# A change to a kernel

A Trainium2 kernel in raw Bass. Each change is traced through the code before it is run; then its result is given, and at the end why.

## The inputs

From the reference program:

~~~python
D_MODEL = 1024
BATCH = 1
SEQ = 256
DEPTH = 2
GRID_W = 64
CTX_LEN = 256
HEAD_DIM = 64
AXIS_DIM = HEAD_DIM // 2
ROPE_THETA = 10000.0
EPS = 1e-6
Q_BLOCK = 128
N_MOD = 6
GLA_HEADS = 4
GLA_DK = 64
GLA_DV = 128
GLA_GATE_RANK = 16
GLA_GATE_NORM = 16.0
GLA_CHUNK = 64
ATT_HEADS = 8
ATT_KV_HEADS = 2
SWA_HEADS = 16
SWA_KV_HEADS = 2
SWA_WINDOW = 128
MOE_GROUPS = 4
MOE_EXPERTS_PER_GROUP = 4
MOE_TOPK = 2
D_EXPERT = 256
EVEN_WIDTHS = (GLA_HEADS * GLA_DK, GLA_HEADS * GLA_DK, GLA_HEADS * GLA_DV, GLA_HEADS * GLA_DV,
               2 * GLA_GATE_RANK, ATT_HEADS * HEAD_DIM, ATT_KV_HEADS * HEAD_DIM, ATT_KV_HEADS * HEAD_DIM)
EVEN_IN = sum(EVEN_WIDTHS)
EVEN_MIX = GLA_HEADS * GLA_DV + ATT_HEADS * HEAD_DIM
ODD_Q = SWA_HEADS * HEAD_DIM
ODD_KV = SWA_KV_HEADS * HEAD_DIM
ODD_IN = ODD_Q + 2 * ODD_KV
ODD_MIX = ODD_Q
N_EVEN = (DEPTH + 1) // 2
N_ODD = DEPTH // 2
DEPTH_2 = 4
N_MIXERS = 4
RMS_EPS = 1e-6
NEG_INF = -1e30
TINY = 1e-30
A_HEADS = D_MODEL // HEAD_DIM
def setup_inputs(seed=0):
    out = dict(first_inputs(seed))
    for name, value in second_inputs(seed + 1).items():
        if name != "x":
            out[name + "_2"] = value
    return out
def setup_inputs(seed=0):
    import zlib
    import numpy as np
    out = dict(_drawn_inputs(seed))
    spreads = {}
    factors = {'norm_mix': 2.797,
     'gla_gate_b': 2.914,
     'gla_out_norm': 5.802,
     'att_q_norm': 8.0,
     'att_k_norm': 8.0,
     'swa_sink': 8.0,
     'swa_q_norm': 8.0,
     'swa_k_norm': 8.0,
     'router_group_b': 55.698,
     'router_expert_b': 18.489,
     'a_cmp_pos_k_2': 14.43,
     'b_sub_gain_2': 29.808,
     'norm_ffn': 3.551,
     'norm_post_2': 4.157}
    for name, (base, spread) in spreads.items():
        noise = np.random.default_rng([zlib.crc32(name.encode()), seed]).standard_normal(out[name].shape)
        drawn = base * np.exp(spread * noise) if base else spread * noise
        out[name] = jnp.asarray(drawn.astype(out[name].dtype))
    for name, factor in factors.items():
        out[name] = (out[name] * factor).astype(out[name].dtype)
    return out
~~~

## The kernel

This version passes the check below. Parts that the changes do not touch are left out, as marked.

~~~python
from contextlib import ExitStack
import numpy as np
import concourse.bass as bass
from concourse import mybir
F32 = mybir.dt.float32
F32R = mybir.dt.float32r
U32 = mybir.dt.uint32
ACT = mybir.ActivationFunctionType
ALU = mybir.AluOpType
AX = mybir.AxisListType
P = 128
S = 256
D = 1024
KT = D // P
LAT, CTX = 0, 1
NT = 2 * S // P
LT = S // P
HALF = 4 * 512
SLOTS = 3
NEG = -1e30
EPS = 1e-6
TINY = 1e-30
HUGE = 3e38
HD = 64
QSCALE = HD ** -0.5
N_MOD = 6
MOD_STEPS = 2 * N_MOD * D // 512
# ... lines 28 to 34 stand in the diff
LEVELS = [64, 32, 16, 8, 4, 2, 1, 128]
MASKED = [m for m in LEVELS if m < 64]
PLAIN = [n for n, m in enumerate(LEVELS) if m >= 64]
N_MASKS = len(MASKED) * P
NE, NG, EPG = 16, 4, 4
FE = 256
CMP_N, CMP_L, CMP_ST = (S - 32) // 16 + 1, 32, 16
LAMBDA_INIT = 0.8 - 0.6 * float(np.exp(-0.3))
IN_BLOCKS = {2: 7, 3: 8, 4: 7, 5: 8}
GATE_AT = {2: 2560, 3: 3072, 4: 2560, 5: 3072}
HEADS_AFTER = {2: 5, 3: 6, 4: 5, 5: 6}
Q_ROOTS = 2 * NT
DENSE = 4
DENSE_PAIRED = 2
TILES = NE + NT * P * 2 // P - 1
SPARE = TILES - NE
PARTS = ("up0", "up1", "down")
# ... lines 52 to 61 left out
G_TILES = NG + LT * P // P - 1
# ... lines 63 to 89 left out
STREAM, N_LOADS = fields(
    [("mod_early", 2 * MOD_EARLY), ("in0", 9 + 2 * MOD_BETWEEN), ("mod_late", 2 * (MOD_STEPS - MOD_EARLY - MOD_BETWEEN)), ("out0", 4),
# ... lines 92 to 122 left out
    before = (p[:, None] < p[None, :]).astype(np.float32)
# ... lines 124 to 154 left out
def host_layout(a):
# ... lines 156 to 158 left out
    w = mod[:2 * MOD_EARLY]
    in0 = chunks_of(np.concatenate([ev[:, 0:1536], ev[:, 1568:2336]], 1))
    for c in range(2 * MOD_BETWEEN):
        w += [in0[c], mod[2 * MOD_EARLY + c]]
    w += [in0[8]] + mod[2 * MOD_EARLY + 2 * MOD_BETWEEN:]
# ... lines 164 to 236 left out
    def next(self, semaphore, n=1):
        self.count[semaphore.name] = self.count.get(semaphore.name, 0) + n
        self.eng.wait_ge(semaphore, self.count[semaphore.name])
# ... lines 240 to 242 left out
def build_program(nc, d_x, d_ctx, d_w, d_small, d_post, d_const, d_late, d_dilated, d_out, layers=6):
    with ExitStack() as stack:
# ... lines 245 to 252 left out
        bank = [stack.enter_context(nc.psum_tensor(f"bank{i}", [P, 512], F32)) for i in range(8)]
# ... lines 254 to 257 left out
        rows = sb("rows", 2 * D)
# ... lines 259 to 270 left out
        earlier = stack.enter_context(nc.sbuf_tensor("earlier", [P, P], mybir.dt.bfloat16))
# ... lines 272 to 299 left out
        dilated = rows[:, 0:3 * LT * S].rearrange("p (g t k) -> p g t k", g=3, t=LT)
        earlier_keys, later_sum, whole_sum = (rows[:, DILATED[n][0]:DILATED[n][1]] for n in ("earlier_keys", "later_sum", "whole_sum"))
        dilated_q = rows[:, DILATED["dilated_q"][0]:DILATED["dilated_q"][1]]
        gate_rows = rows[:, :].rearrange("p (s n) -> p s n", s=2)
# ... lines 304 to 319 left out
        mod_turned = sem("mod_turned")
        mod_ready = sem("mod_ready")
# ... lines 322 to 346 left out
        pt_full, pt_free, q_full = sem("pt_full"), sem("pt_free"), sem("q_full")
# ... lines 348 to 363 left out
        dve_step = sem("dve_step")
# ... lines 365 to 383 left out
        PT = Banks(bank[0:2], pt_full, pt_free)
# ... lines 385 to 417 left out
        mod_rows_late = mix[:, 0:NT, 768:896]
# ... lines 419 to 421 left out
        X = [ar(4104 + 2048 * b, 2048) for b in range(2)]
        X_carry = hT_flat[:, 2048:4096]
        lrT = rows[:, 0:512]
        att_same = hT_flat[:, 0:2048].rearrange("p (s j h t) -> p s j h t", s=2, j=2, h=4)
        att_other = hT_flat[:, 2048:4096].rearrange("p (s j h t) -> p s j h t", s=2, j=2, h=4)
        kst = rows[:, 0:1024].rearrange("p (d f j k) -> p d f j k", d=2, f=2, j=2)
        state = rows[:, 1024:2048].rearrange("p (d f v) -> p d f v", d=2, f=2)
# ... lines 429 to 452 left out
        pairs = [rows[:, 512 * b:512 * b + 512].rearrange("p (h m) -> p h m", h=4) for b in range(2)]
        vcmp = rows[:, 1024:2048].rearrange("p (h n) -> p h n", h=4)
# ... lines 455 to 518 left out
        def _(act):
# ... lines 520 to 527 left out
            def mod_copy(rows, n=1):
                for _ in range(min(n, MOD_STEPS - mod_copies[0])):
                    mod_copies[0] += 1
                    act.wait_ge(mod_full, mod_copies[0])
                    nc.scalar.activation(rows, mod_bank[:, :].rearrange("p (j n) -> p j n", j=4), ACT.Copy).then_inc(mod_copied, 1)
# ... lines 533 to 569 left out
            def features(T, scale_bias=None, split=None, between=None):
                per = 4 // T
                hT = hT4 if T == 4 else hT2
                for j in range(KT // per):
# ... lines 574 to 587 left out
                    if j == 0 and between:
                        between()
# ... lines 590 to 607 left out
            def projected(blocks, first=None, scale=lambda t: 1.0, after=None, between=None, by_tiles=False):
# ... lines 609 to 611 left out
                for n, (dst, T, w) in enumerate(blocks):
# ... lines 613 to 626 left out
                    if between:
                        between(n)
# ... lines 629 to 644 left out
            def early_rows(T, u):
                if early_row(T, u) is None:
                    return
                what, s, h = early_row(T, u)
                b = PT.filled_bank(act)
                nc.scalar.activation((gate_rows, scale_rows, shift_rows)[what][:, s, h * 512:(h + 1) * 512], b[:, :],
                                     ACT.Copy).then_inc(pt_free, 1)
# ... lines 652 to 655 left out
            def pt_drain(dst, width):
                b = PT.filled_bank(act)
                nc.scalar.activation(dst, b[:, 0:width], ACT.Copy).then_inc(pt_free, 1)
            def pT_pair_out(u, width):
                b = PT.filled_bank(act)
# ... lines 661 to 763 left out
            def modulate(i, which, T, split=None, between=None):
                features(T, lambda k, s: (modA[:, i, which, k, s:s + 1], modT[:, 48 * i + 24 * which + k, s:s + 1]), split, between)
            def first_layer(i):
# ... lines 767 to 775 left out
                if i == 0:
                    mod_copy(mod_rows_early, 1)
                normed(NT - 1)
                if i == 0:
                    mod_copy(mod_rows_early, MOD_EARLY - 1)
                    seen.next(mod_ready)
# ... lines 782 to 784 left out
                if i == 0:
                    projected(columns(zs[0], NT, [512, 512, 512, 512, 256]), STREAM["in0"][0],
                              after=lambda n, t: mod_copy(mod_rows_late, int(t == NT - 1 and n < MOD_BETWEEN)))
# ... lines 788 to 818 left out
                if i == 0:
                    seen.next(mod_ready)
# ... lines 821 to 827 left out
                    sparse_experts()
                    return
                modulate(i, 1, T)
                logits_out(T)
                gate_row_copies(T)
                whole["gates2", i] = A.drains
                route_exps(i)
                chunk_high(STREAM["experts1"][0] + 1)
                grouped_experts()
            def gla():
                for dst, scale in ((qT, QSCALE), (kT, 1.0)):
                    for f in range(2):
                        drain((dst[:, f, :], lambda b: b[:, :], scale, None))
                log_exp()
                for d in range(2):
                    part = X[1][:, 1024 * d:1024 * (d + 1)]
                    seen.next(gate_in)
# ... lines 845 to 854 stand in the diff
                def quads(v):
                    return v.rearrange("p (j h t) -> p j h t", j=2, h=2)
                def near_pairs():
                    for s in range(2):
                        for odd in range(2):
                            b = pair_bank(act, level_fill(0, s, odd))
                            for o in range(2):
                                keys, queries = slice(64 * o, 64 * o + 64), slice(64 - 64 * o, 128 - 64 * o)
                                i = nc.scalar.activation(att_same[keys, s, :, odd::2, queries], quads(b[:, :])[keys, :, :, queries], ACT.Copy)
                            i.then_inc(pairs_free, 1)
                def far_pairs():
                    for s in range(2):
                        for odd in range(2):
                            b = pair_bank(act, level_fill(len(LEVELS) - 1, s, odd))
                            nc.scalar.activation(att_other[:, s, :, odd::2, :], quads(b[:, :]), ACT.Copy).then_inc(pairs_free, 1)
                def carry_keys():
                    for d in range(2):
                        b = CARRY.filled_bank(act)
                        nc.scalar.activation(kst[:, d].rearrange("p f j k -> p (f j k)"), b[:, :], ACT.Copy).then_inc(carry_free, 1)
                def carry_state():
                    for d in range(2):
                        b = CARRY.filled_bank(act)
                        for o in range(2):
                            i = nc.scalar.activation(
                                state[64 * o:64 * o + 64, d].rearrange("p f (o v) -> p f o v", o=2)[:, :, o, :],
                                b[64 * o:64 * o + 64, :].rearrange("p (f o v) -> p f o v", f=2, o=2)[:, :, o, :], ACT.Copy)
                        i.then_inc(carry_free, 1)
                exponent(X[0])
                mod_copy(mod_rows_late, 1)
# ... lines 884 to 902 stand in the diff
                    for v in range(2):
                        drain((ak[:, v * 512:(v + 1) * 512], lambda b: b[:, :], 1.0, None))
                    for s in range(2):
                        keys = 512 if s == 0 else 256
                        n_u = LT * 8
                        for u in range(n_u + 2):
                            if s == 0 and u % 2 == 0:
                                early_rows(NT, u)
                                early_rows(NT, u + 1)
                            if u < n_u:
                                seen.next(max_ready)
                                exp_probs(u, bank[2 + u % 4][:, 0:keys], p_ring[u % 3][:, 0:keys], s * 16 + u).then_inc(probs_ready, 1)
                            if u >= 2:
                                pT_pair_out(u - 2, keys)
                            if s == 1:
                                out_high(0, u, n_u)
                else:
# ... lines 920 to 923 left out
                    for u in range(n_u + 2):
                        if u % 2 == 0:
                            early_rows(LT, u)
                            early_rows(LT, u + 1)
# ... lines 928 to 935 left out
            def second_layer(i):
# ... lines 937 to 945 left out
                def between(n):
# ... lines 947 to 963 left out
                projected(blocks[-2:] + blocks[:-2], STREAM[f"in{i}"][0], lambda t: rstd[:, t:t + 1], between=between, by_tiles=True)
# ... lines 965 to 985 left out
            def sparse():
# ... lines 987 to 1002 left out
                def compressed(u):
                    if u == CMP_GELU:
                        gelu_exp(1)
                    if u == CMP_TURN:
                        for src in range(2):
                            for kt in range(2):
                                b = PT.filled_bank(act)
# ... lines 1010 to 1016 left out
                    if u == CMP_KV:
                        pt_drain(kcmpT[:, :], 60)
                        b = PT.filled_bank(act)
# ... lines 1020 to 1029 left out
                    if u in CMP_OUT:
# ... lines 1031 to 1033 left out
                        whole["cmp", qt] = PT.drains
# ... lines 1035 to 1112 left out
        def _(pe):
# ... lines 1114 to 1138 left out
            def mod_turn(rows):
                n = mod_steps[0] - 1
                pe.wait_ge(mod_copied, n + 1)
                for j in range(4):
                    m = n * 4 + j
                    i = nc.tensor.matmul(mod_turn_bank[:, 2 * m:2 * m + 2], rows[:, j, :], cn("pick"), start=True, stop=True)
                return i
            def mod_half(rows, kh):
                w = chunk().rearrange("p (k n) -> p k n", k=4)
                if kh == 0 and mod_steps[0] not in (0, MOD_EARLY):
                    mod_turn(rows)
# ... lines 1150 to 1158 left out
            def mod_step(rows):
                for kh in range(2):
                    mod_half(rows, kh)
            def mod_early():
                pe.wait_ge(mod_cleared, 1)
                keep_active(bank[7], 8)
                for n in range(MOD_EARLY):
                    if n == MOD_EARLY - 1:
# ... lines 1167 to 1170 left out
                mod_turn(mod_rows_early).then_inc(mod_turned, 1)
            def mod_late(n):
                for _ in range(min(n, MOD_STEPS - mod_steps[0])):
                    mod_step(mod_rows_late)
# ... lines 1175 to 1224 left out
            def project(name, T, blocks, between=None, after_chunk=None, begun=0):
                hT = split_views(name, T)
                low0 = seen.count.get("act_low", 0)
                for n, (tiles, w) in enumerate(blocks, begun):
# ... lines 1229 to 1251 left out
                    if between:
                        between(n)
# ... lines 1254 to 1267 left out
            def early_rows(i, T, u):
                if early_row(T, u) is None:
                    return
                what, s, h = early_row(T, u)
                b = PT.take(pe)
                for j in range(4):
                    k = h * 4 + j
                    v = modA[:, i, 1, k, s:s + 1] if what == 1 else modT[:, 48 * i + (16, None, 24)[what] + k, s:s + 1]
                    m = nc.tensor.matmul(b[:, j * P:(j + 1) * P], v.broadcast_to([P, P]), ident, start=True, stop=True)
                m.then_inc(pt_full, 1)
# ... lines 1278 to 1294 left out
            def attend(n_u, score, turn, weigh, lag_events, lead=2, between=None, paired=False, turned=A, filler=DENSE, last=None,
                       ahead=0):
                pT_at = {}
                for u in range(0, ahead, 2 if paired else 1):
                    score(u)
                for step in range(n_u + lead + 1):
                    if step < n_u and not (paired and step % 2):
                        if between:
                            between(step)
                            if paired:
                                between(step + 1)
                        if step + ahead < n_u:
                            score(step + ahead)
                    if lead <= step < n_u + lead:
                        u = step - lead
                        seen.next(lag_events)
                        b = turned.take(pe)
                        for _ in range(min(filler, DENSE_PAIRED) if paired else filler):
                            nc.tensor.matmul(b[:, :], dense[:, 0:P], dense[:, :], start=True, stop=True)
                        turn(u, b).then_inc(turned.full, 1)
                        pT_at[u] = turned.fills
                    if last and step == n_u + lead:
                        last()
                    if step > lead:
                        turned.drained(pe, pT_at[step - lead - 1])
# ... lines 1320 to 1324 left out
            def gla():
                z = zs[0]
                seen.next(mod_ready)
# ... lines 1328 to 1337 left out
                mod_late(MOD_GATES)
# ... lines 1339 to 1345 left out
                                o = (n * 2 + f) * P
                                i = nc.tensor.matmul(banks[odd][:, o:o + P], left(f)[r, keys], right(f)[r, queries],
                                                     start=True, stop=True)
                                if n == 1 and f == 1:
                                    i.then_inc(pairs_full, 1)
                for s in range(2):
                    at = [slice(s * S + j * P, s * S + (j + 1) * P) for j in range(2)]
                    pair_products([(lambda f: kT[:, f, :], lambda f: qT[:, f, :], sl, sl) for sl in at])
                mod_late(MOD_START)
                tile = [slice(0, P), slice(P, S)]
                def level(n):
                    seen.next(level_ready)
                    if n in PLAIN or n - 1 in PLAIN:
                        G.drained(pe)
                    xl = X[n % 2].rearrange("p (w f s t) -> p w f s t", w=2, f=2, s=2)
                    far = LEVELS[n] == P
                    for s in range(2):
# ... lines 1363 to 1369 stand in the diff
                        for f in range(2):
                            for j in range(2):
# ... lines 1372 to 1378 stand in the diff
                            for j in range(2):
# ... lines 1380 to 1386 stand in the diff
                        for f in range(2):
                            for d in range(2):
                                nc.tensor.matmul(out[j][:, f * 256:(f + 1) * 256], xi[:, 2 + d, f, j * P:(j + 1) * P], state[:, d, f, :],
                                                 start=(f == 0 and d == 0), stop=False, skip_group_check=True)
                    return out
                for n in range(len(LEVELS)):
# ... lines 1393 to 1402 stand in the diff
                        b = out[j] if s == LAT else V.take(pe)
                        for h in range(GLA_H):
                            for js in range(2):
                                a = att_same if js == j else att_other
                                i = nc.tensor.matmul(b[:, h * P:(h + 1) * P], a[:, s, js, h, :],
# ... lines 1408 to 1413 stand in the diff
                if i == 0:
                    z = zs[0]
                    seen.next(heads_ready)
                    head_features(lambda t, f: z[:, t, 1536 + f * P:1536 + (f + 1) * P], 4, NT)
                    head_features(lambda t, f: mix[:, t, 512 + f * P:512 + (f + 1) * P], 2, NT)
                    A.drained(pe)
                    q4 = aq.rearrange("p (f t) -> p f t", f=4)
                    k4 = ak[:, 0:1024].rearrange("p (v t) -> p v t", v=2)
                    for s in range(2):
                        keys = 512 if s == 0 else 256
                        k0 = 0 if s == 0 else S
                        def score(u):
                            banks = [SQ.take(pe) for _ in range(2)]
                            for n in range(2):
                                h, qt = (u + n) % 8, u // 8
                                nc.tensor.matmul(banks[n][:, 0:keys], q4[rows_of(h), h // 2, s * S + qt * P:s * S + (qt + 1) * P],
                                                 k4[rows_of(h), h // 4, k0:512], start=True, stop=True).then_inc(q_full, 1)
                        def weigh(u):
                            h = u % 8
                            if h == 0:
                                out_bank[0] = V.take(pe)
                            for j in range(keys // P):
                                t = k0 // P + j
                                m = nc.tensor.matmul(out_bank[0][:, h * HD:(h + 1) * HD], pT_ring[u % 3][:, j * P:(j + 1) * P],
                                                     z[:, t, 2176 + (h // 4) * HD:2176 + (h // 4 + 1) * HD],
# ... lines 1439 to 1446 stand in the diff
                    head_features(lambda t, f: mix[:, t, f * P:(f + 1) * P], 2, NT)
                    for half in range(2):
                        seen.next(heads_ready)
                        head_features(lambda t, f: q_turned[:, t, (4 * half + f) * P:(4 * half + f + 1) * P], 4, LT)
                    A.drained(pe)
                    q8 = aq.rearrange("p (f t) -> p f t", f=8)
                    k4 = ak[:, 0:1024].rearrange("p (v t) -> p v t", v=2)
                    def score(u):
                        banks = [SQ.take(pe) for _ in range(2)]
                        for n in range(2):
                            h, qt = (u + n) % 16, u // 16
                            nc.tensor.matmul(banks[n][:, :], q8[rows_of(h), h // 2, qt * P:(qt + 1) * P], k4[rows_of(h), h // 8, :],
                                             start=True, stop=True).then_inc(q_full, 1)
                    def weigh(u):
                        h = u % 16
                        if h % 8 == 0:
                            out_bank[0] = V.take(pe)
# ... lines 1464 to 1469 left out
                    attend(LT * 16, score, lambda u, b: turn_blocks(p_ring[u % 3], 4, b), weigh, probs_ready,
                           between=lambda u: early_rows(1, LT, u), paired=True, turned=PT, filler=1, ahead=2)
# ... lines 1472 to 1656 left out
            def first_layer(i):
                T = NT if i == 0 else LT
                if i == 0:
                    mod_early()
                    transposes(mix, NT, 4)
                else:
                    seen.next(normed_ready, NT)
                    transposes(mix, NT)
                if i == 0:
                    project("first", NT, [(NT, 512)] * 4 + [(NT, 256)],
                            after_chunk=lambda n, kh: mod_half(mod_rows_late, kh) if n < MOD_BETWEEN else None)
                    pe.wait_ge(small_loaded, 32)
                    project_narrow(NT, sm("lr_w", "p (k n) -> p k n", k=KT), 32)
                    A.drained(pe)
                    CARRY.drained(pe)
                    gla()
                else:
# ... lines 1674 to 1681 stand in the diff
                project("first", T, [(T, 512)] * 2)
                CARRY.drained(pe)
                keep_active(bank[6], 20)
                seen.next(normed_ready, T)
                transposes(mix, T)
                A.drained(pe)
                router(i, T)
                gate_row_products(i, T, 5)
                if i == 0:
                    ranks(0, T, NE)
                    sparse_experts()
                else:
                    ranks(1, T, NG)
                    grouped_experts()
            heads_turned = [0]
            def turn_first():
                turn_tile(mix, 0, lambda h: pe.wait_ge(mix_first, len(mixed)) if h == 0 else None)
            def turn_first_clear():
                PT.drained(pe)
# ... lines 1701 to 1703 left out
            def second_layer(i):
# ... lines 1705 to 1711 left out
                def between(n):
# ... lines 1713 to 1718 left out
                project("project", LT, [(LT, 512)] * (IN_BLOCKS[i] - 1), between, begun=1)
# ... lines 1720 to 1736 left out
            def sparse():
# ... lines 1738 to 1759 left out
                def compressed(u):
                    if u == CMP_TURN:
                        for src in range(2):
                            seen.next(cmp_hid)
                            for kt in range(2):
                                b = PT.take(pe)
                                nc.tensor.transpose(b[:, 0:60], hidden[0:60, src * 256 + kt * P:src * 256 + (kt + 1) * P],
                                                    ident[0:60, 0:60]).then_inc(pt_full, 1)
                        fills["hidden"] = PT.fills
                    if u == CMP_KV:
                        PT.drained(pe, fills["hidden"])
                        b = PT.take(pe)
# ... lines 1772 to 1774 left out
                        b = PT.take(pe)
# ... lines 1776 to 1780 left out
                        fills["kv"] = PT.fills
                    if u in CMP_SCORE:
                        qt = CMP_SCORE.index(u)
                        PT.drained(pe, fills["kv"])
# ... lines 1785 to 1791 left out
                    if u in CMP_PROBS:
                        seen.next(cmp_probs)
                        b = PT.take(pe)
# ... lines 1795 to 1797 left out
                        fills["probs"] = PT.fills
                    if u in CMP_OUT:
                        PT.drained(pe, fills["probs"])
                        for half in range(2):
                            b = PT.take(pe)
# ... lines 1803 to 1832 left out
                def last():
                    PT.drained(pe)
                    C.drained(pe)
                    turn_first()
                attend(LT * 16, score, lambda u, b: turn_blocks(p_ring[u % 3], 2 * (u // 16 + 1), b), weigh, probs_ready,
                       between=compressed, paired=True, turned=PT, filler=1, last=last,
                       ahead=2)
            def differential():
# ... lines 1841 to 1861 left out
                attend(LT * 8, score, lambda u, b: turn_blocks(p_ring[u % 3], u // 8 + 1, b), weigh, probs_mixed, turned=PT, filler=2,
                       last=turn_first_clear, ahead=1)
            def dilated_heads():
# ... lines 1865 to 1896 left out
                attend(LT * 4, score, turn_sum, weigh, maps_ready, turned=PT, filler=1, last=turn_first_clear, ahead=1)
# ... lines 1898 to 1953 left out
        def _(dve):
# ... lines 1955 to 1985 left out
                    chunk_low(first + c)
            def out_low(i, u, n_u):
                m = early_half(i, u - 3, n_u)
                if m is not None:
                    chunk_low(STREAM[f"out{i}"][0] + m // 2, halves=(m % 2,))
            features_split = [0]
            def features_low(name, T, between=None):
                per = 4 // T
                high, low = split_views(name, T)
                hT = hT4 if T == 4 else hT2
                for j in range(KT // per + 1):
                    if j < KT // per:
                        ks = slice(j * per, (j + 1) * per)
                        dve.wait_ge(a_free, split_drains[features_split[0]])
                        features_split[0] += 1
                        n = signal(ve.tensor_copy(high[:, ks, :], hT[:, ks, :]), act_high)
                    if j:
# ... lines 2003 to 2009 stand in the diff
                for h in range(2):
                    at = (slice(None), slice(4 * h, 4 * h + 4), slice(t * P, (t + 1) * P))
                    dve.wait_ge(a_free, split_drains[features_split[0]])
                    features_split[0] += 1
                    then(ve.tensor_copy(high[at], hT2[at]), act_high)
                    signal(ve.tensor_tensor(low[at], hT2[at], high[at], ALU.subtract), act_low)
            def modulation(lo, hi, scaled):
                seen.next(mod_turned)
                then(ve.tensor_tensor(modT[:, lo:hi, :], mod_turn_bank[:, 2 * lo:2 * hi].rearrange("p (m s) -> p m s", s=2),
                                      over(sm("mod_b")[:, lo:hi], 2), ALU.add))
                for i, which in scaled:
                    col = 48 * i + (8, 32)[which]
                    gain = sm(("norm_mix", "norm_ffn")[which])[:, i * KT:(i + 1) * KT]
                    n = ve.scalar_tensor_tensor(modA[:, i, which], modT[:, col:col + 8, :], 1.0, over(gain, 2), ALU.add, ALU.mult)
                signal(n, mod_ready)
            def head_squares(src, H, d, at, last=False):
                then(ve.tensor_tensor(scratch2[:, 0:H * d], src, src, ALU.mult))
                then(ve.tensor_reduce(head_ss[:, at:at + H], scratch2[:, 0:H * d].rearrange("p (h d) -> p h d", h=H), AX.X, ALU.add),
# ... lines 2028 to 2034 left out
            def rotate(src, H, t, turned):
# ... lines 2036 to 2038 left out
                tmp = [turned[:, n, 0:H * 32].rearrange("p (h a f) -> p h a f", h=H, a=2) for n in range(4)]
# ... lines 2040 to 2047 left out
            def head_sums(t):
                dve.wait_ge(heads_squared, t + 1)
                i = ve.tensor_reduce(head_ss[:, 10 * t:10 * t + 10], mix[:, t, 0:640].rearrange("p (h d) -> p h d", h=10), AX.X, ALU.add)
                then(i, sums_ready if t == NT - 1 else dve_step)
            def heads_first(t):
                z = zs[0]
                if t == 0:
                    inv_root()
                scale_heads(z[:, t, 1536:2176], 10, HD, 10 * t)
                gain_heads(z[:, t, 1536:2048], 8, sm("att_q"))
                gain_heads(z[:, t, 2048:2176], 2, sm("att_k"))
                if t < LT:
                    rotate(z[:, t, 1536:2176], 10, t, mix[:, :, 0:512])
                n = twice(mix[:, t, 512:768], z[:, t, 2048:2176], 2)
                if t == NT - 1:
                    signal(n, heads_ready)
            def heads_second(first):
                z = zs[1]
                turned = Z[:, NT * 1280:NT * 1280 + 1024].rearrange("p (n m) -> p n m", n=4)
# ... lines 2067 to 2076 left out
                for t in range(NT):
# ... lines 2078 to 2080 left out
                    if t < LT:
                        rotate(k, 2, t, turned)
# ... lines 2083 to 2085 left out
                for half in range(2):
                    at = slice(512 * half, 512 * (half + 1))
                    for t in range(LT):
                        dve.wait_ge(a_free, whole["q", 1, half, t])
                        src, dst = (v[:, t, at].rearrange("p (h a b f) -> p h a b f", h=8, a=2, b=2) for v in (z, q_turned))
                        tmp = [turned[:, n, :].rearrange("p (h a f) -> p h a f", h=8, a=2) for n in range(4)]
# ... lines 2092 to 2100 left out
            def gla():
                dve.wait_ge(small_loaded, 32)
                then(ve.memset(rows[:, 1024:2048], 0.0))
                for d in range(2):
                    for f in range(2):
# ... lines 2106 to 2108 left out
                        ve.tensor_scalar(X[0][:, at], b[:, :], bias, 0.0, ALU.add, ALU.min)
                        then(ve.tensor_scalar(X[1][:, at], b[:, :], bias, None, ALU.add), v_free)
                        n = ve.scalar_tensor_tensor(X[1][:, at], X[0][:, at], 2.0, X[1][:, at], ALU.mult, ALU.subtract)
                    signal(n, gate_in)
                then(ve.memset(cum[:, :, :, :, 0:1].rearrange("p d f s t -> p (d f s) t"), 0.0))
                for d in range(2):
                    seen.next(gate_soft, 2)
                    for f in range(2):
                        for s in range(2):
                            lo = (2 * d + f) * 512 + s * S
                            n = ve.tensor_tensor_scan(cum[:, d, f, s, 1:S + 1], X[0][:, lo:lo + S], X[1][:, lo:lo + S], 0.0,
# ... lines 2120 to 2124 left out
                def exponents(n):
                    m = LEVELS[n]
                    if n > 1:
                        dve.wait_ge(pairs_full, level_fill(n - 1, 0, 0))
                    xl = X[n % 2].rearrange("p (w g t) -> p w g t", w=2, g=4)
# ... lines 2130 to 2137 left out
                def decayed(n):
                    seen.next(expo_out)
                    ve.tensor_tensor(X[n % 2][:, 0:1024], X[n % 2][:, 0:1024], kT.rearrange("p f t -> p (f t)"), ALU.mult)
                    signal(ve.tensor_tensor(X[n % 2][:, 1024:2048], X[n % 2][:, 1024:2048], qT.rearrange("p f t -> p (f t)"), ALU.mult),
                           level_ready)
                xi = X_carry.rearrange("p (w f t) -> p w f t", w=4, f=2)
                def carry_exponents():
                    for w, (d, s) in enumerate(((0, CTX), (1, CTX), (0, LAT), (1, LAT))):
# ... lines 2146 to 2160 left out
                def take_pairs(n):
                    mask = gla_masks[:, MASKED.index(LEVELS[n])].unsqueeze(1).unsqueeze(1).broadcast_to([P, 2, 2, P])
# ... lines 2163 to 2168 left out
                dve.wait_ge(masks_loaded, 16)
                dve.wait_ge(a_free, whole["z", 0])
                exponents(0)
                for s in range(2):
                    for odd in range(2):
                        b = pair_bank(dve, 2 * s + odd)
                        for j in range(2):
                            n = ve.scalar_tensor_tensor(att_same[:, s, j, odd::2, :], quads(b[:, :])[:, j], 2.0,
                                                        ident.unsqueeze(1).broadcast_to([P, 2, P]), ALU.mult, ALU.mult)
                        signal(n, pairs_free)
                dve.wait_ge(pairs_free, own["pairs_free"])
                decayed(0)
                for n in range(len(LEVELS)):
                    if n + 1 < len(LEVELS):
                        exponents(n + 1)
                    if n == 0:
                        carry_exponents()
# ... lines 2186 to 2192 stand in the diff
                    if n + 1 < len(LEVELS):
                        decayed(n + 1)
# ... lines 2195 to 2206 stand in the diff
                    seen.next(z_act_ready)
                scale_heads(mix[:, t, 0:512], 4, GLA_DV, 4 * t)
                gain_heads(mix[:, t, 0:512], 4, sm("gla_norm"))
                then(ve.tensor_tensor(mix[:, t, 0:512], mix[:, t, 0:512], zs[0][:, t, 1024:1536], ALU.mult))
            def attention_first():
                for s in range(2):
                    keys = 512 if s == 0 else 256
                    def out(u):
                        qt = u // 8
                        b = vbank()
                        at = s * 16 + qt * 8
                        then(ve.reciprocal(rsum[:, 0:8], sums[:, at:at + 8]))
                        signal(ve.tensor_tensor(mix[:, 2 * s + qt, 512:1024].rearrange("p (h d) -> p h d", h=8),
                                                b[:, :].rearrange("p (h d) -> p h d", h=8), over(rsum[:, 0:8], HD), ALU.mult), v_free)
                    for u in range(LT * 8 + 3):
                        if u < LT * 8:
                            b = SQ.filled_bank(dve)
                            signal(ve.tensor_reduce(nmax[:, s * 16 + u:s * 16 + u + 1], b[:, 0:keys], AX.X, ALU.max, negate=True), max_ready)
# ... lines 2225 to 2234 left out
            def attention_second():
# ... lines 2236 to 2246 left out
                for u in range(n_u + 5):
                    if u < n_u:
# ... lines 2249 to 2253 left out
                        then(ve.tensor_reduce(lam[:, 0:1], b[:, :], AX.X, ALU.max, negate=True))
# ... lines 2255 to 2273 left out
            def routing(i, T):
# ... lines 2275 to 2294 left out
                then(ve.tensor_reduce(g_max, gl, AX.X, ALU.max))
# ... lines 2296 to 2298 left out
                then(ve.tensor_reduce(taken, is_max, AX.X, ALU.max))
# ... lines 2300 to 2305 left out
                then(ve.tensor_reduce(weight, picked.rearrange("p t g e -> p t e g"), AX.X, ALU.add))
                then(ve.tensor_reduce(e_max, weight, AX.X, ALU.max))
# ... lines 2308 to 2310 left out
                then(ve.tensor_reduce(total, ge, AX.X, ALU.add))
# ... lines 2312 to 2314 left out
                then(ve.tensor_reduce(total, ee, AX.X, ALU.add))
# ... lines 2316 to 2324 left out
                then(ve.tensor_reduce(rank, before, AX.X, ALU.add))
# ... lines 2326 to 2331 left out
                then(ve.tensor_reduce(total, weight, AX.X, ALU.add))
# ... lines 2333 to 2343 left out
            def group_slots(T, chosen):
# ... lines 2345 to 2347 left out
                ahead = places[:, 64:64 + T * G_TILES].rearrange("p (t j) -> p t j", t=T)
# ... lines 2349 to 2356 left out
                then(ve.tensor_reduce(slot, at, AX.X, ALU.add))
                then(ve.tensor_tensor(ahead, over(slot, G_TILES), under(late("e128")[:, 0:G_TILES], T), ALU.subtract))
                iota = late("iota")
                signal(ve.tensor_tensor(marks[:, :, 0, :], under(iota, T), over(ahead[:, :, 0], P), ALU.is_equal), slots_marked)
                for t in range(T):
                    m = ve.tensor_tensor(marks[:, t, 1:G_TILES, :], under(iota, G_TILES - 1), over(ahead[:, t, 1:G_TILES], P), ALU.is_equal)
                signal(m, slots_marked)
                then(ve.tensor_tensor(extra, extra, late("spare")[:, 0:NG], ALU.mult))
                then(ve.tensor_reduce(spare, extra, AX.X, ALU.add))
# ... lines 2366 to 2371 left out
            def placing(T):
# ... lines 2373 to 2398 left out
                then(ve.tensor_reduce(slots_of[:, 0:T], at, AX.X, ALU.max))
                then(ve.tensor_reduce(slots_of[:, T:2 * T], at, AX.X, ALU.add))
# ... lines 2401 to 2403 left out
                then(ve.tensor_reduce(beyond, table, AX.X, ALU.add))
                then(ve.tensor_scalar(spare_at[:, :], beyond, float(NE - 1), 3.0, ALU.min, ALU.mult), places_ready)
                return slots_of, weight_of, at, best, weights
            def place_weights(T, slots_of, weight_of, at, best, weights):
                for h in range(2):
                    then(ve.tensor_tensor(best, at, over(slots_of[:, h * T:(h + 1) * T], NE), ALU.is_equal))
                    then(ve.tensor_tensor(best, best, weights, ALU.mult))
                    then(ve.tensor_reduce(weight_of[:, h * T:(h + 1) * T], best, AX.X, ALU.add))
# ... lines 2412 to 2507 left out
            def first_layer(i):
                T = NT if i == 0 else LT
                if i == 0:
                    modulation(0, 4 * MOD_EARLY, [(0, 0)])
# ... lines 2512 to 2573 left out
            def biased(u, bias, slope, maps, split=False):
# ... lines 2575 to 2585 left out
                signal(ve.tensor_reduce(nmax[:, maps * u:maps * (u + 1)], dst, AX.X, ALU.max, negate=True), max_ready)
            def sparse():
# ... lines 2588 to 2595 left out
                ve.memset(rows[:, 1024:2048], 0.0)
# ... lines 2597 to 2628 left out
                def compressed(u):
# ... lines 2630 to 2634 left out
                    if u in CMP_SOFT:
# ... lines 2636 to 2641 left out
                        then(ve.tensor_reduce(rsum[:, 0:16], sc, AX.X, ALU.max))
                        signal(ve.tensor_tensor(sc, sc, over(rsum[:, 0:16], CMP_N), ALU.subtract), cmp_in)
                    if u - 1 in CMP_SOFT:
# ... lines 2645 to 2647 left out
                        then(ve.tensor_reduce(rsum[:, 0:16], sc, AX.X, ALU.add))
# ... lines 2649 to 2693 left out
            def differential():
# ... lines 2695 to 2697 left out
                signal(ve.tensor_reduce(lam[:, 0:2], prod, AX.X, ALU.add), cmp_in)
# ... lines 2699 to 2822 left out
        def _(pool):
# ... lines 2824 to 2883 left out
                nc.gpsimd.tensor_copy(earlier[:, :], late("before")).then_inc(earlier_ready, 1)
# ... lines 2885 to 2896 left out
            for i in range(2, layers):
# ... lines 2898 to 2911 left out
                if i == 2 and layers > 4:
                    pool.dma_start(rows[:, 0:N_DILATED], d_dilated).then_inc(dilated_loaded, 16)
        @block.sync
        def _(sp):
# ... lines 2916 to 2921 left out
            def load(n):
                if n == STREAM["in0"][0] + SLOTS:
                    sp.dma_start(small[:, n_early:], d_small[:, n_early:]).then_inc(small_loaded, 16)
                if n == STREAM["mod_late"][0]:
# ... lines 2926 to 3031 left out
~~~

## The check

Each version is built for the chip and then run in the instruction-level simulator with its race detector on. The run must end, and the outputs must be finite and agree with the reference within bounds. A version can fail by a data race, a semaphore race, a deadlock, NaN or inf, wrong values, a read of memory that it has not written, or a refusal by the build. The simulator fills memory that was never written with NaN and refuses most reads of bytes that still belong to an earlier tile. The race detector takes semaphore waits and drains, with what follows from them, as order. Queue order serves between TensorE's matmuls and transposes, except in the row-tile case below; on another engine it does not order a compute instruction's write after an earlier compute instruction's read, whatever the distance. It also counts as data races, when nothing orders them, two engines on one PSUM bank and 32-partition quadrant, reads included; two matmuls from different row tiles of one tiling mode into one bank and quadrant; and two Pool instructions in which different Q7 cores both read or both write the same 16 partitions, the cores being counted from each operand's start partition. A wait on an engine's compute instruction covers its earlier compute instructions. Most reads of SBUF or PSUM bytes last written under another tensor's name are refused, padding included.

## Change 1, to the kernel above

~~~diff
--- before.py
+++ after.py
@@ -28,7 +28,7 @@
 MOD_EARLY = 2 * D // 512
 MOD_BETWEEN = 4
 MOD_GATES, MOD_START = 1, 2
-MOD_LEVELS = [1, 2, 2, 2, 2, 2, 2, 0]
+MOD_LEVELS = [1, 1, 1, 2, 2, 2, 2, 0]
 GLA_H, GLA_DK, GLA_DV = 4, 64, 128
 GLA_GATE_NORM = 16.0
 GATE_RANK = 16
@@ -845,10 +845,12 @@
                     nc.scalar.activation(part, part, ACT.Exp).then_inc(gate_soft, 1)
                     seen.next(gate_soft, 1 + d)
                     nc.scalar.activation(part, part, ACT.Ln, bias=1.0).then_inc(gate_soft, 1)
-                mod_copy(mod_rows_late, MOD_GATES)
+                    if d == 0:
+                        mod_copy(mod_rows_late, MOD_GATES)
                 act.wait_ge(a_free, whole["z", 0])
                 for t in range(NT):
                     nc.scalar.activation(mix[:, t, 0:640], zs[0][:, t, 1536:2176], ACT.Square).then_inc(heads_squared, 1)
+                mod_copy(mod_rows_late)
                 def exponent(xl):
                     seen.next(expo_in)
                     nc.scalar.activation(xl, xl, ACT.Exp, scale=1.0 / GLA_GATE_NORM).then_inc(expo_out, 1)
@@ -884,19 +886,20 @@
                 exponent(X[1])
                 exponent(X_carry)
                 near_pairs()
-                mod_copy(mod_rows_late, MOD_START - 1)
-                exponent(X[0])
-                carry_keys()
                 mod_copy(mod_rows_late, MOD_LEVELS[0])
-                carry_state()
-                mod_copy(mod_rows_late, MOD_LEVELS[1])
-                for n in range(3, len(LEVELS)):
+                for n in range(2, len(LEVELS)):
                     exponent(X[n % 2])
+                    if n == 2:
+                        carry_keys()
+                    if n == 3:
+                        carry_state()
                     mod_copy(mod_rows_late, MOD_LEVELS[n - 1])
                 far_pairs()
+                mod_copy(mod_rows_late)
                 for t in range(NT):
                     i = silu(zs[0][:, t, 1024:1536], zs[0][:, t, 1024:1536])
                 i.then_inc(z_act_ready, 1)
+                mod_copy(mod_rows_late)
             def attention_heads(i):
                 if i == 0:
                     q_features(aq, 4, NT, QSCALE)
@@ -1363,7 +1366,7 @@
                         pair_products([(lambda f: xl[:, 0, f, s, :], lambda f: xl[:, 1, f, s, :], tile[j], tile[1 - j if far else j])
                                        for j in range(2)])
                 xi = X_carry.rearrange("p (w f t) -> p w f t", w=4, f=2)
-                def carried():
+                def carried_keys():
                     seen.next(level_ready)
                     for d in range(2):
                         b = CARRY.take(pe)
@@ -1372,7 +1375,7 @@
                                 o = (f * 2 + j) * P
                                 i = nc.tensor.transpose(b[:, o:o + P], xi[:, d, f, j * P:(j + 1) * P], ident)
                         i.then_inc(carry_full, 1)
-                    mod_late(MOD_LEVELS[1] - 1)
+                def carried_state():
                     for d in range(2):
                         b = CARRY.take(pe)
                         for f in range(2):
@@ -1380,7 +1383,7 @@
                                 i = nc.tensor.matmul(b[:, f * 256:(f + 1) * 256], kst[:, d, f, j, :],
                                                      z[:, 2 + j, 512 + f * 256:512 + (f + 1) * 256], start=(j == 0), stop=(j == 1))
                         i.then_inc(carry_full, 1)
-                    mod_late(1)
+                def carried_out():
                     CARRY.drained(pe)
                     out = [V.take(pe) for _ in range(2)]
                     for j in range(2):
@@ -1393,10 +1396,13 @@
                     level(n)
                     if n == 1:
                         V.drained(pe)
-                        out = carried()
-                    else:
-                        mod_late(MOD_LEVELS[n])
-                mod_turn(mod_rows_late).then_inc(mod_turned, 1)
+                        carried_keys()
+                    if n == 2:
+                        carried_state()
+                    if n == 3:
+                        out = carried_out()
+                    mod_late(MOD_LEVELS[n])
+                mod_late(1)
                 for s in range(2):
                     G.drained(pe, G.fills - 2 * (1 - s))
                     for j in range(2):
@@ -1408,6 +1414,8 @@
                                                      z[:, 2 * s + js, 512 + h * P:512 + (h + 1) * P],
                                                      start=(s == CTX and h == 0 and js == 0), stop=(js == 1), skip_group_check=True)
                         i.then_inc(v_full, 1)
+                mod_late(1)
+                mod_turn(mod_rows_late).then_inc(mod_turned, 1)
             def rows_of(h):
                 return slice(64 * (h % 2), 64 * (h % 2) + 64)
             def first_attention(i):
@@ -1439,8 +1447,12 @@
                                                      start=(j == 0), stop=(j == keys // P - 1))
                             if h == 7:
                                 m.then_inc(v_full, 1)
+                        def rows(u):
+                            if u == 2:
+                                seen.next(mod_ready)
+                            early_rows(0, NT, u)
                         attend(LT * 8, score, lambda u, b: turn_blocks(p_ring[u % 3], keys // P, b), weigh, probs_ready,
-                               between=(lambda u: early_rows(0, NT, u)) if s == 0 else None, paired=True, turned=PT, filler=1, ahead=2)
+                               between=rows if s == 0 else None, paired=True, turned=PT, filler=1, ahead=2)
                 else:
                     z = zs[1]
                     seen.next(heads_ready)
@@ -1674,8 +1686,6 @@
                     project("first", NT, [(NT, 256)] + [(LT, 512)] * 2)
                     A.drained(pe)
                     CARRY.drained(pe)
-                if i == 0:
-                    seen.next(mod_ready)
                 first_attention(i)
                 V.drained(pe)
                 transposes(mix, T)
@@ -2003,7 +2013,7 @@
                         ks = slice((j - 1) * per, j * per)
                         dve.wait_ge(act_high, n - (j < KT // per))
                         signal(ve.tensor_tensor(low[:, ks, :], hT[:, ks, :], high[:, ks, :], ALU.subtract), act_low)
-                    if j == 1 and between:
+                    if j == 0 and between:
                         between()
             def rows_low(t, name="project"):
                 high, low = split_views(name, LT)
@@ -2186,7 +2196,7 @@
                     if n in (1, 2):
                         for t in range(2 * n - 2, 2 * n):
                             head_sums(t)
-                    if 3 <= n < 6:
+                    if 3 <= n < 7:
                         heads_first(n - 3)
                     if n not in PLAIN:
                         take_pairs(n)
@@ -2195,12 +2205,11 @@
                     if n == 0:
                         carry_decayed()
                 signal(ve.memset(head_ss[:, 0:1], 0.0), gla_done)
-                heads_first(3)
-                modulation(4 * MOD_EARLY, 4 * MOD_STEPS, [(0, 1), (1, 0), (1, 1)])
                 for t in range(NT):
                     b = vbank()
                     then(ve.tensor_copy(mix[:, t, 0:512], b[:, :]), v_free)
                     head_squares(mix[:, t, 0:512], 4, GLA_DV, 4 * t, t == NT - 1)
+                modulation(4 * MOD_EARLY, 4 * MOD_STEPS, [(0, 1), (1, 0), (1, 1)])
             def gla_output(t):
                 if t == 0:
                     inv_root()
~~~

### Trace

1. Hunks in order.
- MOD_LEVELS becomes [1, 1, 1, 2, 2, 2, 2, 0], a build-time count of modulation steps per level.
- ACT gate loop: the first late `mod_copy` moves inside `d == 0`, and one copy is added after the squares. It touches mod_bank, mod_rows_late, mod_full and mod_copied.
- ACT levels: `carry_keys` goes to n=2 and `carry_state` to n=3. Copies are redistributed, with one after `far_pairs` and one after `silu`.
- PE: `carried` is split into keys (n=1), state (n=2) and out (n=3), on CARRY, V, kst and state.
- PE: `mod_late(1)` is added before and after the outputs, and the final `mod_turn` follows the outputs.
- PE attention: the `mod_ready` wait moves from before `first_attention` to `u == 2` of `between`.
- DVE: `between` in `features_low` moves to j=0; `heads_first(3)` moves to n=6; `modulation` moves after the V copies.

2. Are the step counts whole? MOD_STEPS = 2·6·1024/512 = 24. Four steps are early and four go between chunks, so 16 remain. On PE: 1 + 2 + (1+1+1+2+2+2+2+0 = 11) + 1 + 1 = 16. On ACT: 1 (d=0), 1 (squares), 1 (after `exponent(X[0])`), 1 (`MOD_LEVELS[0]`), then n=2..7 give 1,1,2,2,2,2 = 10, then 1 and 1: 16. The totals match, and `mod_copy` defaults to n=1, so the calls without a count are legal.

3. Can the interleaving lock, first trips? Number the late steps 8 to 23. PE step k+1 begins with `pe.wait_ge(mod_copied, n + 1)` for step k, and ACT copy k waits mod_full. PE does step 8 after the gate products. Those use V banks, which DVE frees in its gate loop with v_free; the printed lines of that loop wait on nothing from ACT's exponentials. ACT copies step 8 at d=0, so the second `gate_soft` is only delayed.
Copy 9 now precedes `exponent(X[0])`. PE step 9 follows the plain pair products, which need no exponent, and DVE drains those before `decayed(0)`. Step 10 needs copy 9, and copy 10 comes after `exponent(X[0])`. Then level(0), step 11, `near_pairs` and copy 11 line up. No cycle here.

4. Middle trips. PE: level 1, V.drained, `carried_keys` (level_ready 3, signalled after `decayed(1)`), step 12. ACT at n=2: exponent, `carry_keys`, copy 12. PE: level 2, `carried_state`, step 13. ACT at n=3: exponent, `carry_state`, copy 13. The n=3 exponent waits for DVE `exponents(3)`, which waits pairs_full of level 1's last fill; PE reaches it before `carried_state`. PE: level 3, `carried_out`, steps 14 and 15; ACT n=4 copies 14 and 15. The same pairing holds through n=7 with steps 20 and 21. level_ready is consumed in the order 1, 2, carry, 4, as it is signalled.

5. Last trips. After level 7 PE does step 22, which needs copy 21. ACT does `far_pairs`, copy 22, `silu`, copy 23. PE makes the outputs, does step 23 (needs copy 22), then `mod_turn`, which waits mod_copied 24. DVE now drains V before `seen.next(mod_turned)`. The order matters: the context outputs need V banks back before PE can reach `mod_turn`, and DVE gives them back first. With `modulation` still ahead of the copies this would have locked; it was moved too.

6. Is kst or state read too early, or X_carry overwritten? `carried_state` takes CARRY for two more fills, which wait for ACT's drains of the earlier fills if CARRY has two banks; its definition is left out. `carried_out` begins with `CARRY.drained(pe)`, so state is written. X_carry and att_other are both `hT_flat[:, 2048:4096]`. `far_pairs` writes it only after level 7's pairs_full, and PE issued `carried_out` at n=3, earlier in its queue. PE work completes in order by the Trainium skill's TensorE page, so this overlay is ordered.

7. `heads_first(3)` at n=6: `head_sums(3)` ran at n=2. It has t ≥ LT, so no rotate, and writes z[:, 3, 1536:2176] and mix[:, 3, 512:768]. mod_rows_late is mix columns 768 to 896, disjoint. ACT's squares of those rows are covered by heads_squared. Attention output later writes mix 512:1024, over mod_rows_late, but DVE has passed mod_turned by then.

8. In `features_low`, `between` now runs after high copy 0 and before low 0. At j=1 `n` is reassigned before use, so `act_high` counts stay right. The bodies passed as `between` on DVE are left out.

9. Does the later mod_ready wait still cover the data? `early_rows` reads modT columns from 16 up, exactly what the late `modulation` writes. `attend` calls `between(0)` and `between(1)` at step 0, before the wait. If `early_row(NT, 0)` or `(NT, 1)` is not None, PE reads modT while DVE may still write it. `early_row` is left out, and the printed lines only show that it can return None. From u=2 the wait is met first, once, with s == 0, and the count becomes 2.
DVE signals mod_ready before attention, so no deadlock. The local name `rows` shadows the buffer only in `first_attention`, whose printed lines do not use the buffer.

10. Does that wait also guard a PSUM bank? DVE reads mod_turn_bank in `modulation`. PE now issues head features (A), score(0) and score(2) before it waits. ACT reads scores from `bank[2 + u % 4]`, so banks 2 to 5 are all written by then. PT is `bank[0:2]`, and `turn` first writes it at step 2, after the wait. V is live beside PT and SQ and two are taken at once, so V is banks 6 and 7, and mod_turn_bank lies in 0 to 5. In 0 or 1 `score` and `turn` leave it untouched before the wait, given step 9; in 2 to 5 PE's score would meet DVE's read with nothing between, a bank conflict by the skill's PSUM page. Its definition is left out, so this stays open. mod_bank is safe either way: PE itself waits mod_copied 24.

11. Weighing. Counts, deadlock order, overlays and the reordered DVE work close on printed lines. The riskiest access is PE's attention work ahead of `if u == 2: seen.next(mod_ready)`. For `score` it is closed if early rows start at u=2 and the turn bank is one of PT's two; that choice of u fits such a layout, but the definitions are unseen. No printed line shows a fault, so the forecast is a pass, with a data race as the main alternative.

Verdict before the run: it passes the check (chance of passing: 62 in 100).

### Result

The version failed with a data race.

~~~text
PsumBankConflict: PSUM bank conflict (core 0): PE WRITE(bank5) and the earlier DVE READ(bank5) both use PSUM bank 5, partitions 0-31, and nothing orders them: the earlier instruction is DVE instruction #193 and engine PE is only synchronized with DVE instructions through #184.
Prior Instruction I-12425 : DVE TensorTensor wait:S[mod_turned]>=2 out=[dt.float32@modT_set+32:[[192, 128], [1, 160]]] in=[dt.float32@bank5_set+32:[[512, 128], [1, 160]], dt.float32@small_set+32:[[2892, 128], [1, 80], [0, 2]]] op=AluOpType.add  update:S[dve_step]++1
Current Instruction I-4216 :  PE Matmult out=[dt.float32@bank5_set:[[512, 128], [1, 512]]] in=[dt.float32@arena_float32_set+526848:[[8200, 64], [1, 512]], dt.float32@arena_float32_set+525312:[[8200, 64], [1, 128]]] start_tensor_calc=True stop_tensor_calc=True tile_size=(64, 128) tile_position=(64, 0)  update:S[q_full]++1
~~~

## Trying a fix

Step 10 found it and left it open: mod_turn_bank is bank5. DVE #193 adds from it; the q_full Matmult writing bank5 is score(2)'s second product, issued at step 0, while PE knows DVE only through #184. The wait must come in between(0), ahead of score(2).

~~~diff
--- before.py
+++ after.py
@@ -1449,5 +1449,5 @@
                                 m.then_inc(v_full, 1)
                         def rows(u):
-                            if u == 2:
+                            if u == 0:
                                 seen.next(mod_ready)
                             early_rows(0, NT, u)
~~~

attend calls between(0) before score(2), so PE waits for the second mod_ready before banks 4 and 5 are written; score(0) takes only banks 2 and 3. Any early row at u=0 or 1 is covered too. DVE signals mod_ready without needing a score, so no cycle arises, and the count stays two. The remaining risk is another hidden access in the head features, whose banks are left out, though they raised no conflict before this message. Chance of passing: 88 in 100.

The patched version passed the check.

The run confirms the wait at `u == 0`; the patched version was not run on a chip. It cures the fault by ordering `score(2)` after the read, and gives up the overlap of `modulation` with `score(2)`. "The wait must come in between(0)" is too narrow: any point between PE's last `mod_turn` and `score(2)` serves. SQ's definition is left out, but `bank[2 + u % 4]` in ACT's `exp_probs` call puts units 0 and 1, which `score(0)` makes, in banks 2 and 3.

## Why change 1 failed

A wait in `between(u)` guards nothing that `attend` issues ahead of that call. Before the change, `seen.next(mod_ready)` stood ahead of `first_attention`, and `modulation` signals mod_ready after its bank read, so every score followed it. On a chip, the Trainium skill's PSUM page has a TensorE write and a VectorE read on one bank and quadrant at once raise `PSUM_COLLISION`, with wrong data read; the overlap depends on timing.

The trace in hindsight. Step 10 raised the right pair, `score` against the read in `modulation`, and narrowed the turn bank to 0 to 5. Step 11 turned the open point into a pass by supposing a layout that fits `u == 2`, without asking what the removed wait had protected.

Printed code leaned the other way. By the trace's own narrowing, a turn bank in at least four of the six candidates would race, since the score banks 2 to 5 are all written before `between(2)`. With `modulation` now behind the V copies, no other printed PE wait ahead of those scores reaches the DVE read.

Step 9's worry about `early_rows` at u of 0 or 1 is not what the message names, and the patched version's wait covers it too. The step counts in steps 2 to 5 recount correctly: 16 late steps on each engine, and mod_copied 24 at the end.

To carry over. When a semaphore wait is moved into a callback of a software-pipelined loop, list everything that the engine issues between the wait's old place and its new one, the loop's early work included (here `score` under `ahead=2`). Check each access there, by PSUM bank and quadrant as well as by address, against the accesses that the wait used to cover.
